# A change to a kernel

A Trainium2 kernel in raw Bass. Each change is traced through the code before it is run; then its result is given, and at the end why.

## The inputs

From the reference program:

~~~python
D_MODEL = 1024
BATCH = 1
SEQ = 256
DEPTH = 2
GRID_W = 64
CTX_LEN = 256
N_EVEN = (DEPTH + 1) // 2
N_ODD = DEPTH // 2
EPS = 1e-6
ROPE_HEAD_DIM = 64
ROPE_FREQS = ROPE_HEAD_DIM // 4
ROPE_BASE = 10000.0
SC_WIDTH = D_MODEL // 2
DA_HEADS = 4
DA_HEAD_DIM = ROPE_HEAD_DIM
DA_V_DIM = 2 * DA_HEAD_DIM
DA_QK_WIDTH = DA_HEADS * 2 * DA_HEAD_DIM
DA_WIDTH = DA_HEADS * DA_V_DIM
Q_BLOCK = 128
EVEN_SPLITS = (SC_WIDTH, 2 * SC_WIDTH, 3 * SC_WIDTH, 3 * SC_WIDTH + DA_QK_WIDTH, 3 * SC_WIDTH + 2 * DA_QK_WIDTH)
EVEN_IN = 3 * SC_WIDTH + 2 * DA_QK_WIDTH + DA_WIDTH
EVEN_OUT = SC_WIDTH + DA_WIDTH
POOL_WINDOWS = (2, 4, 8, 16)
POOL_RADII = tuple(w // 2 for w in POOL_WINDOWS)
POOL_GROUPS = 4
POOL_WIDTH = D_MODEL // 2
POOL_GROUP_DIM = POOL_WIDTH // POOL_GROUPS
RET_HEADS = 4
RET_QK_DIM = ROPE_HEAD_DIM
RET_V_DIM = 2 * RET_QK_DIM
RET_QK_WIDTH = RET_HEADS * RET_QK_DIM
RET_WIDTH = RET_HEADS * RET_V_DIM
RET_CHUNK = 128
ODD_OUT = POOL_WIDTH + RET_WIDTH
TOP_K = 4
def setup_inputs(seed=0):
    out = dict(first_inputs(seed))
    for name, value in second_inputs(seed + 1).items():
        if name != "x":
            out[name + "_2"] = value
    return out
def setup_inputs(seed=0):
    import zlib
    import numpy as np
    out = dict(_drawn_inputs(seed))
    spreads = {}
    factors = {'da_q_norm': 5.52,
     'da_k_norm': 4.811,
     'da_lq1': 7.666,
     'da_lk1': 8.0,
     'da_lq2': 6.449,
     'da_lk2': 8.0,
     'da_subln_g': 2.728,
     'pool_scale': 3.641,
     'ret_gn_g': 6.269,
     'ffn_conv_b': 8.0,
     'g_post_mix_2': 2.937,
     'attn_norm_w_2': 2.945,
     'hgrn_lb_2': 3.703,
     'hgrn_norm_w_2': 6.402,
     'g_post_ffn_2': 4.393,
     'b_router_2': 4.231,
     'b_gu_2': 8.0,
     'b_down_2': 8.0}
    for name, (base, spread) in spreads.items():
        noise = np.random.default_rng([zlib.crc32(name.encode()), seed]).standard_normal(out[name].shape)
        drawn = base * np.exp(spread * noise) if base else spread * noise
        out[name] = __import__('jax').numpy.asarray(drawn.astype(out[name].dtype))
    for name, factor in factors.items():
        out[name] = (out[name] * factor).astype(out[name].dtype)
    return out
~~~

## The kernel

This version passes the check below. Parts that the changes do not touch are left out, as marked.

~~~python
from contextlib import ExitStack
import numpy as np
import concourse.bass as bass
from concourse import mybir
ALU = mybir.AluOpType
ACT = mybir.ActivationFunctionType
AX = mybir.AxisListType
F32 = mybir.dt.float32
I32 = mybir.dt.int32
P = 128
D = 1024
DC = D // P
S = 256
T2 = 512
FFN = 2816
FC = FFN // P
EPS = 1e-6
LAM0 = 0.2
NE = 32
# ... lines 20 to 25 stand in the diff
HC = 32
VEC = [("cin", 16), ("c2", 8), ("mod_b0", 48), ("n1_0", 8), ("n2_0", 8), ("scw", 12), ("qg", 1), ("kg", 1),
       ("lq1", 1), ("lk1", 1), ("lq2", 1), ("lk2", 1), ("subln", 1), ("hlb", 8),
       ("mod_b1", 48), ("mod_b2", 48), ("n1_1", 8), ("n2_1", 8),
       ("pscale", 4), ("decf", 4), ("decb", 4), ("gng", 1),
       ("fcw_0", 66), ("fcw_1", 66), ("fcb_0", 22), ("fcb_1", 22),
       ("gpm", 8), ("gqm", 8), ("anw", 4), ("hnw", 4), ("gpf", 8), ("gqf", 8),
       ("bgu", 512), ("bdn", 256)]
TAB = [("ones", 256), ("eps", 1), ("ident", 128), ("bd64", 128), ("rot", 128), ("cos", 256), ("sin", 256),
       ("tri", 128), ("hmask", 128), ("rbase", 256), ("iota", 2 * CAP), ("bidx", MAXB + 1),
       ("hreset", 256), ("fold4", NE), ("fold", 64)]
LATE = [("lncnt", 512), ("invc", 1024)]
def offsets(spec):
    at, out = 0, {}
    for name, n in spec:
        out[name] = (at, n)
        at += n
    return out, at
VOFF, NV = offsets(VEC)
TOFF, NT = offsets(TAB)
VLATE, TLATE = VOFF["mod_b1"][0], TOFF["tri"][0]
def tables():
    t = {}
    p = np.arange(P)
    t["ident"] = np.eye(P)
    t["ones"] = np.ones((P, 2 * P))
# ... lines 52 to 74 left out
    t["iota"] = np.broadcast_to(np.arange(2 * CAP) % CAP, (P, 2 * CAP))
    t["bidx"] = np.broadcast_to(np.arange(MAXB + 1), (P, MAXB + 1))
# ... lines 77 to 80 left out
    return [np.ascontiguousarray(np.concatenate([np.asarray(t[n], np.float32).reshape(P, w) for n, w in spec], axis=1))
            for spec in (TAB, LATE)]
def program(nc, xin, vec, tab, late, brouter, mod_w, ev_w_in, ev_w_out, od_w_in, od_w_out, pool_w,
            ffn_w_up, ffn_w_down, w_ada, w_in2, w_out2, w_router, w_gu, w_down, out):
    with ExitStack() as ctx:
        def sb(name, shape, dt=F32):
# ... lines 87 to 96 stand in the diff
        modv = sb("modv", [P, 3, 48, 2])
        gsc = sb("gsc", [P, 6, DC, 2])
        cs = sb("cs", [P, DC, 32])
        sel = sb("sel", [P, 64])
        sm = sb("sm", [P, 128])
        brow = sb("brow", [1, NE])
        rows = sb("rows", [P, 2, 256])
        topi = sb("topi", [P, 8], mybir.dt.uint32)
        wr = sb("wr", [P, DC, NE])
        itab = rows.rearrange("p a b -> p (a b)")[:, 0:3 * (MAXB + 1)].bitcast(I32).rearrange("p (r b) -> p r b", r=3)
        bank = [ctx.enter_context(nc.psum_tensor(f"bank{i}", [P, 512], F32)) for i in range(8)]
        def V(name, a=0, b=None):
            at, n = VOFF[name]
            return vecs[:, at + a:at + (n if b is None else b)]
        def V1(name, i=0):
            return V(name, i, i + 1)
        def C(name, a=0, b=None):
            at, n = TOFF[name]
            return tabs[:, at + a:at + (n if b is None else b)]
        ident, ones, bd64, rotm = C("ident"), C("ones", 0, P), C("bd64"), C("rot")
        def late_row(i):
            return xT[:, i, S:T2]
# ... lines 119 to 131 left out
        w_full = [sem(f"w_full{i}") for i in range(RING)]
        w_used = sem("w_used")
        names = {}
        def G(name):
            if name not in names:
                names[name] = sem(name)
            return names[name]
# ... lines 139 to 142 left out
        places = []
        ring_now = [RING]
        ring_use = [[0, -1] for _ in range(RING)]
        def place():
            i = min(range(ring_now[0]), key=lambda i: ring_use[i][1])
            uses, last = ring_use[i]
            ring_use[i] = [uses + 1, len(places)]
            places.append((i, uses, last))
            return i, uses
        def full(eng, key):
            b, n = turn[key]
            eng.wait_ge(bank_full[b], n + 1)
            return bank[b]
# ... lines 156 to 158 left out
        def release(ins, key):
            ins.then_inc(bank_free[turn[key][0]], 1)
# ... lines 161 to 195 left out
        AM = [half(41), half(47)]
        ST = [[big[:, 21 + n // 4, P * (n % 4):P * (n % 4) + P] for n in range(8)],
# ... lines 198 to 200 left out
            q0 = 64 * (hs[0] % 2)
            return tiles[q0:q0 + 64, hs[0] // 2:hs[0] // 2 + len(hs), P * qt:P * qt + P]
        def a2_turned(c):
            return (0, 1, 2, 3) if c < 2 else (0, 1, 4, 5)
        def a2_stat(u):
# ... lines 206 to 215 stand in the diff
        GL = big[:, 6, :]
        LI = big[:, 7, :]
        SI = big[:, 8, :]
        AV = big[:, 9, :]
        AC = big[:, 10, :]
# ... lines 221 to 228 stand in the diff
        posn = big[:, 13, 0:64].rearrange("p (t e) -> p t e", t=2)
        gate = big[:, 13, 64:128].rearrange("p (t e) -> p t e", t=2)
        offt = big[:, 13, 128:128 + MAXB + 1]
        lg = big[:, 13, 192:256].rearrange("p (t e) -> p t e", t=2)
        lr = big[:, 13, 256:320].rearrange("p (t e) -> p t e", t=2)
        msk = big[:, 13, 320:384].rearrange("p (t e) -> p t e", t=2)
        cum = big[:, 13, 384:416]
# ... lines 236 to 244 stand in the diff
                for i in range(4)]
        WSUM = [wring[:, NARROW + 2 + i, :].rearrange("p (t k n) -> p t k n", t=4, k=4) for i in range(2)]
        PART = [[wring[:, NARROW + 4, 768 * i + S * x:768 * i + S * x + S] for x in range(3)] for i in range(2)]
        COUT = [tmp[:, 4:6, :], big[:, 22:24, :]]
        PRODUCTS = {}
        order = 0
        for i in range(NPAIR + 1):
            for name in (("first", "t4", "t2", "t1", "b21", "t3") if i == 0 else
                         ("first", "b22", "t2", "t1", "b21", "t3", "t4")):
# ... lines 254 to 257 left out
        def pair_banks(i, half):
            return [bank[4 * (i % 2) + x][:, 0:half] for x in range(4)]
        PAIR_SLOT = {}
        SUMMED = [(0, 5)] + [(1, part) for part in range(5)] + [(2, 1), (2, 2)]
        at_half = [wring[:, NARROW + i // 2, D * (i % 2):D * (i % 2) + D] for i in range(10)]
        MODW = at_half[0:3]
        LATEW, LATE_SUM = [wring[:, 9, 0:D], wring[:, 9, D:], wring[:, 10, 0:D]], [wring[:, 11, 0:D], wring[:, 11, D:]]
        ACC = [at_half[6:8], at_half[3:5], at_half[5:7], at_half[7:8], at_half[8:9], at_half[9:10],
# ... lines 266 to 272 left out
        MOE = {}
# ... lines 274 to 277 left out
        def _(pe):
            pending = [0]
            def mm(o, l, r, start, stop, inc=None):
                ins = pe.matmul(o, l, r, start=start, stop=stop, skip_group_check=True)
                if inc is not None:
                    ins.then_inc(inc, 1)
                elif pending[0]:
                    ins.then_inc(w_used, 1)
                    pending[0] -= 1
                return ins
            def claim(key, b=None):
                if b is None:
# ... lines 290 to 295 left out
                return bank[b], bank_full[b]
            def slot(src):
                stream.append(src)
                i, uses = place()
                pe.wait_ge(w_full[i], 16 * (uses + 1))
                return wring[:, i, :]
            def done():
                pending[0] += 1
            def stat(key, mat, srcs, waits):
                bk, fl = claim(key)
                for i, s in enumerate(srcs):
                    waits(i)
                    last = i == len(srcs) - 1
                    mm(bk[:, 0:s.shape[-1]], mat, s, i == 0, last, fl if last else None)
            def norm(n):
                T = NORM[n][2]
                stat(("stat", n), ones, [hT[:, c, 0:T] for c in range(DC)],
# ... lines 313 to 324 left out
            def modulation(m, part):
                w = (mod_w[0], mod_w[1], w_ada[0])[m].rearrange("(p t) n -> p t n", t=8)
                bk, fl = claim(("mr", m, part), 7)
                for s in range(4):
                    ws = slot((w[:, 2 * s:2 * s + 2, D * part:D * part + D], 2048)).rearrange("p (k n) -> p k n", k=2)
# ... lines 330 to 335 left out
            def reduce(m, part):
                i = SUMMED.index((m, part))
                ws = ACC[i]
# ... lines 339 to 354 left out
            def project(keys, src, n, T, wait=True, first=0, tok0=0):
                ws = slot(src).rearrange("p (k n) -> p k n", k=8)
# ... lines 357 to 364 left out
            def project_rows(tag, w, c0, n, tiles, cols=range(2)):
                for s in cols:
                    ws = slot(colsrc(w, c0 + 256 * s)).rearrange("p (k n) -> p k n", k=8)
# ... lines 368 to 374 left out
            def contract(tag, w, srcs, T, waits, behind=None, between=None):
                ng = (len(srcs) + 7) // 8
                for pair in range(4):
                    b2 = [claim((tag, 2 * pair + cc)) for cc in range(2)]
                    for g in range(ng):
                        k0, k1 = 8 * g, min(8 * g + 8, len(srcs))
                        ws = slot(colsrc(w, 256 * pair, 256, k0, k1)).rearrange("p (k n) -> p k n", n=256)
# ... lines 382 to 393 left out
            def ffn_seven(l, T):
                n, half = 1 + 2 * l, T // 2
                norm(n)
                own = {}
# ... lines 398 to 538 left out
            def fill(u, held):
                ws = held.rearrange("p (k n) -> p k n", k=8)
# ... lines 541 to 566 left out
            for h in range(4):
                stat(("os", h), ones, [hT[:, h, :]], lambda i: pe.wait_ge(G("o_squared"), h + 1))
# ... lines 569 to 617 left out
            ws = slot((pool_w[0].rearrange("g c d -> c g d"), 512))
# ... lines 619 to 658 left out
            def a_pv(pair):
# ... lines 660 to 663 left out
                for i in range(len(hs)):
                    for kt in range(qt + 1):
                        for u, (bk, fl) in zip(pair, bks):
                            h = A2[u][1][i]
                            q0 = 64 * (h % 2)
                            at = P * (i * (qt + 1) + kt)
# ... lines 670 to 678 left out
            def hgrn_in(h):
# ... lines 680 to 684 left out
                for g in range(4):
                    bk, fl = claim(("dl", h, g))
                    ns = [n for n in (g, g + 4) if n < 7]
                    for n in ns:
                        mm(bk[:, P * (n // 4):P * (n // 4) + P],
# ... lines 690 to 692 left out
            def hgrn_out(h):
# ... lines 694 to 696 left out
                for tt in range(2):
                    mm(bk[:, P * tt:P * tt + P], IR[tt][:, P * h:P * h + P], AM[h % 2][:, P * tt:P * tt + P],
                       tt == 0, False)
                for n in range(1, 8):
                    mm(bk[:, HC * n:HC * n + HC], ST[h % 2][n], QE[h][:, HC * n:HC * n + HC],
# ... lines 702 to 731 left out
            for h in range(4):
                stat(("or2", h), ones, [hT[:, 4 + h, 0:S]], lambda i: freed(pe, ("or", h)))
            contract("wo2", w_out2[0], CAT2, S, lambda k: pe.wait_ge(G("cat2"), k + 1))
            stat("post", ones, [hT[:, c, 0:S] for c in range(DC)], lambda c: freed(pe, ("wo2", c)))
# ... lines 736 to 738 left out
            for i in range(4):
                for q in range(4):
                    ins = mm(bk[NE * q:NE * q + NE, P * i:P * i + P], V("bgu")[:, 4 * q + i::16], ident, i == 0, i == 3)
            ins.then_inc(fl, 1)
            bk, fl = claim("bd")
            for i in range(2):
                for r in range(4):
                    ins = mm(bk[NE * r:NE * r + NE, P * i:P * i + P], V("bdn")[:, 2 * r + i::8], ident, i == 0, i == 1)
# ... lines 747 to 750 left out
            for k in range(DC):
                s = k % 4
                hwait(5, k)
                mm(bk[NE * s:NE * s + NE, 0:S], wr[:, k, :], hT[:, k, 0:S], k < 4, k >= 4, fl if k == DC - 1 else None)
            freed(pe, "lp")
            for tt in range(2):
                bk, fl = claim(("lg", tt))
                mm(bk[:, 0:NE], LP[:, P * tt:P * tt + P], C("fold4"), True, False)
                mm(bk[:, 0:NE], ones[0:1, :], brow[0:1, :], False, True, fl)
            def turn_h2(tt):
                for g in range(2):
                    bk, fl = claim(("h2", tt, g), 6 + g)
                    for i in range(4):
                        ins = pe.transpose(bk[:, P * i:P * i + P], hT[:, 4 * g + i, P * tt:P * tt + P], ident)
# ... lines 765 to 768 left out
            for tt in range(2):
                bk, fl = claim(("rank", tt))
                mm(bk[:, 0:NE], C("tri"), msk[:, tt, :], True, tt == 0, fl if tt == 0 else None)
                if tt:
                    mm(bk[:, 0:NE], ones, msk[:, 0, :], False, True, fl)
            bk, fl = claim("count")
            for tt in range(2):
                mm(bk[:, 0:NE], ones, msk[:, tt, :], tt == 0, tt == 1, fl if tt else None)
# ... lines 777 to 783 stand in the diff
                for r in range(4):
                    ins = mm(bk[NE * r:NE * r + NE, P * tt:P * tt + P], gate[:, tt, :], ident, tt == 0, tt == 1)
            ins.then_inc(fl, 1)
            base = len(stream)
# ... lines 788 to 796 stand in the diff
                if inc is not None:
                    ins.then_inc(inc, 1)
            def halves(bk, i):
                return bk[CAP * i:CAP * i + CAP, :]
            def kchunk(x, k):
                at = P * (k % 4) + CAP * (k // 4)
                return x[:, at:at + CAP]
            def gather(sels, inc):
                pe.wait_ge(G("m_sel"), sels)
# ... lines 806 to 812 stand in the diff
                    ins = pe.transpose(dst[:, P * c:P * c + P], src[:, P * c:P * c + P], ident)
                ins.then_inc(inc, 1)
            def turn_act(hf):
                for c in (2 * hf, 2 * hf + 1):
                    at = 256 * (c // 2) + c % 2
                    ins = pe.transpose(bank[6 + c // 2][:, P * c:P * c + P], AV[:, at:at + 255:2], ident)
                    if c % 2:
                        ins.then_inc(G("m_at"), 1)
            def token_ids(sels, inc):
                pe.wait_ge(G("m_sel"), sels)
                for tt in range(2):
                    xmm(bank[7][0:1, 0:CAP], IDS[:, tt:tt + 1], SEL[:, tt, :], tt == 0, tt == 1,
                        G("m_rows") if tt else inc)
            def bias():
# ... lines 827 to 835 stand in the diff
                            inc = G("m_glu") if q == 1 else G("m_lin")
                        elif t < 7 and q == 3:
                            inc = G("moe_used")
                        elif t == 0 and q == 0:
                            inc = first
                        xmm(halves(bank[4 + q // 2], q % 2), kchunk(XG, t), ws[:, T2 * q:T2 * q + T2], False, t == 7, inc)
            def down(e, n, ss=range(4)):
                for s in ss:
                    if s < 2:
                        pe.wait_ge(G("m_ac"), 2 * n + s - 1)
                    ws = wslot(GUC + s, e).rearrange("p (j n) -> p j n", j=2)
                    for j in range(2):
                        k = 2 * s + j
                        for i in range(2):
                            last = j == 1 and i == 1
                            xmm(halves(bank[6], i), kchunk(AC, k), ws[:, j, T2 * i:T2 * i + T2], k == 0, k == 7,
                                (G("m_y") if s == 3 else G("moe_used")) if last else None)
            def scatter(inc=None, halfway=None):
                for c4 in range(4):
                    if c4 == 2 and halfway:
                        halfway()
                    for i in range(2):
                        c = 4 * i + c4
                        xmm(bank[c // 2][:, S * (c % 2):S * (c % 2) + S],
                            YK[CAP * i:CAP * i + CAP, P * c4:P * c4 + P], SGT[CAP * i:CAP * i + CAP, :],
# ... lines 861 to 866 left out
            nblk = pe.value_load(itab[0:1, 2, MAXB:MAXB + 1], min_val=NE, max_val=MAXB - 1)
            pe.wait_ge(G("m_rows_out"), 1)
            flip(bank[7], XS, 4, G("m_x"))
# ... lines 870 to 872 left out
            gate_up(range(8), 0)
            gather(2, G("moe_used"))
# ... lines 875 to 877 left out
            for i in range(2):
                for r in range(4):
                    of = slice(NE * r, NE * r + NE)
                    xmm(accs[r][:, S * i:S * i + S], BD[of, P * i:P * i + P], GT[of, :], i == 0, True)
# ... lines 882 to 884 left out
            flip(bank[7], XS, 4, G("m_x"))
# ... lines 886 to 888 left out
            pe.wait_ge(G("m_oh"), 2)
            bias()
            down(0, 1, range(2))
            token_ids(3, None)
            down(0, 1, range(2, 4))
# ... lines 894 to 903 stand in the diff
                    pe.wait_ge(G("m_oh"), b + 2)
                    pe.wait_ge(G("m_lin_in"), b + 1)
                pe.wait_ge(G("m_yk"), b)
                scatter(None, banks_read)
                bias()
# ... lines 909 to 915 left out
            flip(bank[7], SGS.rearrange("p t s -> p (t s)"), 2, G("m_gt"))
# ... lines 917 to 920 left out
            for n, c in enumerate((0, 1, 2, 3, 6, 7, 4, 5)):
# ... lines 922 to 925 left out
                mm(bank[4][:, 0:S], ones, hT[:, c, 0:S], n == 0, n == DC - 1, G("fin_stat") if n == DC - 1 else None)
        @block.scalar
        def _(act):
            chain = [0]
            def link(ins):
                chain[0] += 1
                ins.then_inc(G("act_chain"), 1)
                act.wait_ge(G("act_chain"), chain[0])
            def A(o, i, f, **kw):
                return act.activation(o, i, f, **kw)
            def rstd(key, o, n, width):
                bk = full(act, key)
                r = A(o, bk[:, 0:width], ACT.Ln, scale=1.0 / n, bias=C("eps"))
# ... lines 939 to 943 left out
            def norm_root(n, ready):
# ... lines 945 to 947 left out
                for c in range(DC):
                    ready(c)
                    A(hT[:, c, 0:T], xT[:, c, 0:T], ACT.Square).then_inc(G("x_squared"), 1)
# ... lines 951 to 967 left out
            def ffn_seven(l, T):
                half = T // 2
                for i in range(NPAIR + 1):
                    if i < NPAIR:
                        act.wait_ge(G(f"st_prod{l}"), PRODUCTS[i, "first"])
                        if i >= 2:
                            act.wait_ge(G(f"st_c22{l}"), i - 1)
                        A(PART[i % 2][0][:, 0:half], pair_banks(i, half)[0], ACT.Copy).then_inc(G(f"st_p1{l}"), 1)
# ... lines 976 to 985 left out
                    if i < NPAIR:
# ... lines 987 to 992 left out
                        A(COUT[i % 2][:, 0, 0:half], pair_banks(i, half)[0], ACT.Copy).then_inc(G(f"st_c11{l}"), 1)
# ... lines 994 to 1090 left out
            act.dma_start(xT[:, 2:DC, S:T2], late.rearrange("p (k s) -> p k s", s=S)).then_inc(G("late_loaded"), 16)
            link(A(sm[:, 24:32], vecs[:, VOFF["decf"][0]:VOFF["decf"][0] + 8], ACT.Exp))
            link(A(sm[:, 24:32], sm[:, 24:32], ACT.Copy, scale=-1.0))
            def decay(h):
# ... lines 1095 to 1099 left out
                A(EXPB, DISTB, ACT.Exp, scale=sm[:, 28 + h:29 + h]).then_inc(G("decays"), 1)
# ... lines 1101 to 1133 left out
            A(sm[:, 32:36], sm[:, 32:36], ACT.Sigmoid).then_inc(G("lb"), 1)
# ... lines 1135 to 1164 left out
            def a_exp(u):
                qt, hs = A2[u]
                w = P * (qt + 1)
                st = a2_stat(u)
                act.wait_ge(G("a_max"), u + 1)
                for i in range(len(hs)):
                    ins = A(tmp[:, u % 4, w * i:w * i + w], tmp[:, u % 4, w * i:w * i + w], ACT.Exp,
                            bias=st[:, i:i + 1], accum_out=st[:, 4 + i:5 + i])
                ins.then_inc(G("a_exp"), 1)
            def a_copy(u):
# ... lines 1175 to 1177 left out
                release(A(tmp[:, 4 + u % 2, :], bk[:, :], ACT.Copy), ("apt", u))
            def a_take(u):
# ... lines 1180 to 1183 left out
                A(a2_heads(OA_ALL, u), o, ACT.Copy)
                release(A(a2_heads(hT[:, :, S:T2], u), o, ACT.Square), ("ao", u))
            def copy_kdt(h):
# ... lines 1187 to 1189 left out
                release(A(KDT[h % 2], bk[:, 0:S], ACT.Copy), ("kdt", h))
            def take_or(h):
                bk = full(act, ("or", h))
                A(OR[h], bk[:, 0:S], ACT.Copy)
# ... lines 1194 to 1229 left out
            for c in range(DC):
                bk = full(act, ("wo2", c))
                A(Y2[c], bk[:, 0:S], ACT.Copy, scale=pgain[:, c:c + 1])
# ... lines 1233 to 1236 left out
            release(A(BG, bk[:, :], ACT.Copy), "bg")
            bk = full(act, "bd")
            release(A(BD, bk[:, 0:S], ACT.Copy), "bd")
            norm(5, lambda c: act.wait_ge(G("x_mixed"), c + 1))
            bk = full(act, "lp")
            release(A(LP, bk[:, 0:S], ACT.Copy), "lp")
# ... lines 1243 to 1249 stand in the diff
                A(rt[:, 32 * tt:32 * tt + 32], lg[:, tt, :], ACT.Exp, bias=sm[:, 104 + tt:105 + tt]).then_inc(G("gate_exp"), 1)
            take_h2(1)
            bk = full(act, "gt")
            release(A(GT, bk[:, 0:S], ACT.Copy), "gt")
            def take_rows_x(n):
                act.wait_ge(G("m_rows"), n)
                A(XS, bank[7][:, :], ACT.Copy).then_inc(G("m_rows_out"), 1)
            def take_columns(n):
                act.wait_ge(G("m_xn"), n - 2)
                act.wait_ge(G("m_lin"), n - 1)
                A(XG, XN, ACT.Copy).then_inc(G("m_xg"), 1)
            def sig(n):
                act.wait_ge(G("m_glu_in"), n)
                A(SI, GL, ACT.Sigmoid, scale=1.702).then_inc(G("m_sig"), 1)
            def take_act(n):
# ... lines 1265 to 1270 stand in the diff
            act.wait_ge(G("tables"), 2)
            nblk = act.value_load(itab[0:1, 2, MAXB:MAXB + 1], min_val=NE, max_val=MAXB - 1)
# ... lines 1273 to 1284 stand in the diff
            for c in range(6):
                A(hT[:, c, 0:S], bank[c // 2][:, S * (c % 2):S * (c % 2) + S], ACT.Square).then_inc(G("fin_sq_act"), 1)
            act.wait_ge(G("fin_stat"), 1)
            link(A(tmp[:, 0, 0:S], bank[4][:, 0:S], ACT.Ln, scale=1.0 / D, bias=C("eps")))
            A(tmp[:, 0, 0:S], tmp[:, 0, 0:S], ACT.Exp, scale=-0.5).then_inc(G("fin_rstd"), 1)
        @block.vector
        def _(dve):
            chain = [0]
            v = dve
            def link(ins):
                chain[0] += 1
                ins.then_inc(G("dve_chain"), 1)
                dve.wait_ge(G("dve_chain"), chain[0])
            def TT(o, a, b, op):
                return v.tensor_tensor(o, a, b, op)
            def TS(o, a, s1, s2, op0, op1=None):
                return v.tensor_scalar(o, a, s1, s2, op0, op1) if op1 is not None else v.tensor_scalar(o, a, s1, None, op0)
# ... lines 1302 to 1319 left out
            def norm(n):
                T = NORM[n][2]
                dve.wait_ge(G("rstd"), n + 1)
                for c in range(DC):
                    TT(hT[:, c, 0:T], xT[:, c, 0:T], tmp[:, 0, 0:T], MUL).then_inc(G("x_scaled"), 1)
            def residual(tag, m, part, T):
                for c in range(DC):
                    bk = full(dve, (tag, c))
                    for hf in range(T // S):
                        ins = STT(xT[:, c, S * hf:S * hf + S], bk[:, S * hf:S * hf + S],
                                  modv[:, m, 8 * part + c, hf:hf + 1], xT[:, c, S * hf:S * hf + S], MUL, ADD)
# ... lines 1331 to 1333 left out
            def accumulate(m, part, ts=range(8)):
                i = SUMMED.index((m, part))
                for t in ts:
# ... lines 1337 to 1346 left out
            def residual_pair(tag, m, part, pair, T):
                for c in (2 * pair, 2 * pair + 1):
                    bk = full(dve, (tag, c))
                    for hf in range(T // S):
                        ins = STT(xT[:, c, S * hf:S * hf + S], bk[:, S * hf:S * hf + S],
                                  modv[:, m, 8 * part + c, hf:hf + 1], xT[:, c, S * hf:S * hf + S], MUL, ADD)
                    release(ins, (tag, c))
            def weight_sums(l, i):
                at, uses, last = places[PAIR_SLOT[l, i]]
                ws = wring[:, at, :].rearrange("p (k n) -> p k n", k=8)
                b11, b12, b21, b22 = ws[:, 0:4, 0:P], ws[:, 0:4, P:], ws[:, 4:8, 0:P], ws[:, 4:8, P:]
                t1, t2, t3, t4 = (WSUM[i % 2][:, t] for t in range(4))
                dve.wait_ge(w_full[at], 16 * (uses + 1))
# ... lines 1360 to 1457 left out
            TT(sm[0:64, 1:2], V("lq2")[0:64], V("lk2")[0:64], MUL).then_inc(G("lam_prod"), 1)
            TT(sm[:, 32:36], V("hlb", 0, 4), V("hlb", 4, 8), SUB).then_inc(G("lb_diff"), 1)
# ... lines 1460 to 1464 left out
            TS(sm[:, 4:5], sm[:, 2:3], sm[:, 3:4], LAM0, SUB, ADD).then_inc(G("lam"), 1)
# ... lines 1466 to 1483 left out
            def att_max(u):
# ... lines 1485 to 1491 left out
                TS(sm[:, o:o + 2], sm[:, o + 6:o + 8], -0.125, None, MUL).then_inc(G("att_max"), 1)
            def att_p(u):
# ... lines 1494 to 1496 left out
                e0, e1 = tmp[:, 2 * (u % 2), 0:w], tmp[:, 2 * (u % 2) + 1, 0:w]
# ... lines 1498 to 1501 left out
                STT(e0, e0, sm[:, o + 4:o + 5], e1, MUL, SUB).then_inc(G("att_p"), 1)
# ... lines 1503 to 1574 left out
                link(v.tensor_tensor_scan(cs_, C("ones"), RCAT[g], 0.0, MUL, ADD))
# ... lines 1576 to 1593 left out
            TS(sm[:, 36:40], sm[:, 32:36], -1.0, 1.0, MUL, ADD).then_inc(G("lb_rest"), 1)
            norm(4)
            dve.wait_ge(G("lb_rest"), 1)
            for h in range(4):
                freed(dve, ("frg", h))
                TS(KD[h], KE[h], sm[:, 36 + h:37 + h], sm[:, 32 + h:33 + h], MUL, ADD).then_inc(G("forget"), 1)
# ... lines 1600 to 1610 left out
            def gates(h):
# ... lines 1612 to 1616 left out
                TS(sm[:, 120:121], sm[:, 32:33], 1.0, None, MUL).then_inc(G("g_ready"), 1)
            def a_max(u):
                qt, hs = A2[u]
                n, w = len(hs), P * (qt + 1)
                st = a2_stat(u)
# ... lines 1622 to 1629 left out
                TS(st[:, 0:n], st[:, 4:4 + n], -1.0, None, MUL).then_inc(G("a_max"), 1)
            def a_p(u):
                qt, hs = A2[u]
                n, w = len(hs), P * (qt + 1)
                st = a2_stat(u)
# ... lines 1635 to 1637 left out
                TT(t, t, st[:, 0:n].unsqueeze(2).to_broadcast([P, n, w]), MUL).then_inc(G("a_p"), 1)
            def hgrn_states(h):
# ... lines 1640 to 1642 left out
                am, st = AM[h % 2], ST[h % 2]
# ... lines 1644 to 1646 left out
                for n in range(7):
                    bk = full(dve, ("dl", h, n % 4))
                    d = bk[:, P * (n // 4):P * (n // 4) + P]
                    if n == 0:
                        ins = v.tensor_copy(st[1], d)
                    else:
                        ins = STT(st[n + 1], st[n], DECAY(h)[:, n:n + 1], d, MUL, ADD)
# ... lines 1654 to 1658 left out
                TS(sm[:, 121:122], sm[:, 32:33], 1.0, None, MUL).then_inc(G("states"), 1)
# ... lines 1660 to 1691 left out
            for c in range(DC):
                link(TT(Y2[c], Y2[c], tmp[:, 0, 0:S], MUL))
                TT(xT[:, c, 0:S], xT[:, c, 0:S], Y2[c], ADD).then_inc(G("x_mixed"), 1)
            norm(5)
            top = sm[:, 40:56]
            idxf = sm[:, 56:64]
            for tt in range(2):
# ... lines 1699 to 1703 left out
                link(TS(sm[:, 104 + tt:105 + tt], top[:, 8 * tt:8 * tt + 1], -1.0, None, MUL))
                link(v.tensor_copy(idxf, topi[:, 0:8]))
                link(TS(msk[:, tt, :], C("iota", 0, NE), idxf[:, 0:1], None, ALU.is_equal))
                for i in range(1, 4):
                    ins = STT(msk[:, tt, :], C("iota", 0, NE), idxf[:, i:i + 1], msk[:, tt, :], ALU.is_equal, ADD)
# ... lines 1709 to 1712 left out
                TS(sm[:, 122:123], sm[:, 32:33], 1.0, None, MUL).then_inc(G("neg_top"), 1)
# ... lines 1714 to 1721 left out
            link(TS(nb, bk[:, 0:NE], float(CAP), 1.0, ALU.is_gt, ADD))
            for i in range(2, 4):
                ins = STT(nb, bk[:, 0:NE], float(CAP * i), nb, ALU.is_gt, ADD)
# ... lines 1725 to 1727 left out
            freed(dve, "count")
            link(v.tensor_tensor_scan(cum, C("ones", 0, NE), nb, 0.0, MUL, ADD))
            minus_p = C("rbase", 0, 1)
            link(TS(le, cum, minus_p, 0.0, ADD, ALU.is_le))
            link(TT(le2, le, cum, MUL))
            v.tensor_reduce(col[:, 0:1], le, AX.X, ADD)
# ... lines 1734 to 1741 stand in the diff
            TS(itab[:, 1, 0:NE], cum, -1.0, None, ADD)
            link(v.tensor_copy(itab[:, 2, MAXB:MAXB + 1], cum[:, NE - 1:NE]))
            TS(sm[:, 123:124], sm[:, 32:33], 1.0, None, MUL).then_inc(G("tables"), 1)
            for tt in range(2):
                dve.wait_ge(G("gate_exp"), tt + 1)
                link(v.tensor_tensor_reduce(out=gate[:, tt, :], in0=rt[:, 32 * tt:32 * tt + 32], in1=msk[:, tt, :],
                                            scale=1.0, scalar=0.0, op0=MUL, op1=ADD,
                                            accum_out=sm[:, 106 + tt:107 + tt]))
                link(v.reciprocal(sm[:, 108 + tt:109 + tt], sm[:, 106 + tt:107 + tt]))
                link(TS(gate[:, tt, :], gate[:, tt, :], sm[:, 108 + tt:109 + tt], None, MUL))
# ... lines 1752 to 1757 stand in the diff
            def select(e, b):
                for tt in range(2):
                    ins = TS(SEL[:, tt, :], C("iota", 0, CAP), offt[:, bass.ds(b, 1)], posn[:, tt, bass.ds(e, 1)], ADD,
                             ALU.is_equal)
                ins.then_inc(G("m_sel"), 1)
            def one_hot(e):
                one = C("fold").rearrange("p (l e) -> p l e", l=2)[:, :, bass.ds(e, 1)]
                v.tensor_copy(OH, one.to_broadcast([P, 2, CAP])).then_inc(G("m_oh"), 1)
            def gselect(e, b, n):
                for tt in range(2):
                    ins = TS(SGS[:, tt, :], C("iota"), offt[:, bass.ds(b, 1)], posn[:, tt, bass.ds(e, 1)], ADD,
                             ALU.is_equal)
                ins.then_inc(G("m_gs_raw"), 1)
                dve.wait_ge(G("m_gs_raw"), n)
                for tt in range(2):
                    ins = TS(SGS[:, tt, :], SGS[:, tt, :], gate[:, tt, bass.ds(e, 1)], None, MUL)
                ins.then_inc(G("m_gs"), 1)
            def take_x(n):
                dve.wait_ge(G("m_x"), n)
                v.tensor_copy(XG, bank[7][:, :]).then_inc(G("m_xg"), 1)
            def activate(n, e):
                dve.wait_ge(G("m_glu"), n)
                TS(GL, bank[4][:, :], 7.0, None, ALU.min).then_inc(G("m_glu_in"), 1)
                one_hot(e)
                dve.wait_ge(G("m_lin"), n)
                TS(LI, bank[5][:, :], 7.0, -7.0, ALU.min, ALU.max).then_inc(G("m_lin_in"), 1)
# ... lines 1784 to 1788 left out
                TT(AV, LI, SI, MUL).then_inc(G("m_act"), 1)
            def take_ids(n, held):
                dve.wait_ge(G("m_rows"), n + 1)
                if held is not None:
                    dve.wait_ge(G("m_xn"), held)
                v.tensor_copy(ITOK[0:1, :], bank[7][0:1, 0:CAP]).then_inc(G("m_tok"), 1)
            def take_y(n):
                dve.wait_ge(G("m_y"), n)
                v.tensor_copy(YK, bank[6][:, :]).then_inc(G("m_yk"), 1)
            dve.wait_ge(G("tables"), 2)
            nblk = dve.value_load(itab[0:1, 2, MAXB:MAXB + 1], min_val=NE, max_val=MAXB - 1)
            one_hot(0)
            select(0, 0)
            e1 = dve.value_load(itab[0:1, 0, 1:2], min_val=0, max_val=NE - 1)
            dve.wait_ge(G("m_rows"), 1)
            select(e1, 1)
            take_x(1)
            activate(1, e1)
            e2 = dve.value_load(itab[0:1, 0, 2:3], min_val=0, max_val=NE - 1)
# ... lines 1808 to 1811 left out
            with dve.Fori(1, nblk) as b:
                ep = dve.value_load(itab[0:1, 0, bass.ds(b - 1, 1)], min_val=0, max_val=NE - 1)
                en = dve.value_load(itab[0:1, 0, bass.ds(b + 1, 1)], min_val=0, max_val=NE - 1)
                es = dve.value_load(itab[0:1, 0, bass.ds(b + 2, 1)], min_val=0, max_val=NE - 1)
# ... lines 1816 to 1819 left out
                activate(b + 1, en)
                take_ids(b + 2, b)
            fgain = sm[:, 112:120]
            TT(fgain, V("gqf"), modv[:, 2, 40:48, 0], MUL)
            el = dve.value_load(itab[0:1, 0, bass.ds(nblk - 1, 1)], min_val=0, max_val=NE - 1)
# ... lines 1825 to 1832 stand in the diff
                ins = STT(YF[c], bank[c // 2][:, S * (c % 2):S * (c % 2) + S], fgain[:, c:c + 1], tmp[:, 0, 0:S], MUL, MUL)
                if c < DC - 1:
                    ins.then_inc(G("y_final"), 1)
                else:
                    link(ins)
                    TT(xT[:, c, 0:S], xT[:, c, 0:S], YF[c], ADD).then_inc(G("x_last"), 1)
        @block.gpsimd
        def _(pool):
            source = hT.rearrange("p (i c) t -> p i c t", i=2)
            target = XN.rearrange("p (c i s) -> p i c s", c=4, i=2)
            pool.wait_ge(G("tables"), 2)
            nblk = pool.value_load(itab[0:1, 2, MAXB:MAXB + 1], min_val=NE, max_val=MAXB - 1)
            with pool.Fori(1, nblk) as b:
                pool.wait_ge(G("m_tok"), b)
                pool.wait_ge(G("m_xg"), b + 1)
                pool.tensor_tensor(PACE, IDS[0:1, 0:1], IDS[0:1, 1:2], ALU.add)
                for g in range(CAP // 16):
                    _, toks = nc.values_load_multi_w_load_instructions(
                        ITOK[0:1, 16 * g:16 * g + 16], engines=[pool.engine], min_val=0, max_val=S - 1,
                        skip_runtime_bounds_check_because="each is 0 or the number of one token, below S")
                    for i, t in enumerate(toks):
                        s = 16 * g + i
                        ins = pool.tensor_copy(target[:, :, :, s:s + 1], source[:, :, :, bass.ds(t, 1)])
                ins.then_inc(G("m_xn"), 1)
            for c in range(DC - 1):
                pool.wait_ge(G("y_final"), c + 1)
                pool.tensor_tensor(xT[:, c, 0:S], xT[:, c, 0:S], YF[c], ALU.add).then_inc(G("x_final"), 1)
        @block.sync
        def _(sp):
            sp.dma_start(xT[:, :, :], xin).then_inc(G("x_loaded"), 16)
            n0 = MOE["slot0"]
            def load(n, src, w):
                i = places[n][0]
                sp.dma_start(wring[:, i, 0:w] if len(src.shape) == 2 else
                             wring[:, i, 0:w].rearrange("p (k n) -> p k n", k=src.shape[1]),
                             src).then_inc(w_full[i], 16)
            def wait_free(n):
                i, uses, last = places[n]
                if last >= 0:
                    sp.wait_ge(w_used, min(last + 1, n))
                if last == PAIR_SLOT["back", 0]:
                    for part in range(5):
                        full(sp, ("mr", 1, part))
                if last == PAIR_SLOT["back", 1]:
                    full(sp, ("mr", 2, 1))
                    full(sp, ("mr", 2, 2))
            def load_mod(n):
                m, part = SUMMED[n // 8]
                t = n % 8
                if n == 0:
                    sp.wait_ge(w_used, PAIR_SLOT["free"])
                if n == 8:
                    sp.wait_ge(G("st_prod0"), PRODUCTS[NPAIR - 1, "b22"])
                    sp.wait_ge(G("st_out0"), NPAIR)
                if n == 48:
                    sp.wait_ge(G("st_prod1"), PRODUCTS[NPAIR - 1, "b22"])
                    sp.wait_ge(G("st_out1"), NPAIR)
                if n >= 3:
                    sp.wait_ge(G("mod_acc"), summed[n - 2])
                w = (mod_w[0], mod_w[1], w_ada[0])[m].rearrange("(p t) n -> p t n", t=8)
                sp.dma_start(mod_tile(n), w[:, t, D * part:D * part + D]).then_inc(G(f"modw_in{n % 3}"), 16)
            at = PAIR_SLOT["down", 0] + NARROW - 1
            beside = {PAIR_SLOT["out"] + NARROW - 1: range(0, 8), at: range(8, 16), at + 1: range(16, 28),
                      at + 2: range(28, 38), at + 3: range(38, 48), PAIR_SLOT["down", 1] + NARROW - 1: range(48, 56),
                      PAIR_SLOT["down", 1] + NARROW: range(56, 64)}
            for n, (src, w) in enumerate(stream):
                wait_free(n)
                load(n, src, w)
                for k in beside.get(n, ()):
                    load_mod(k)
            def expert(s, e):
# ... lines 1904 to 1921 stand in the diff
            sp.wait_ge(G("stored"), 16 * DC)
def columns(a):
    return np.asarray(a).reshape(-1, P).T
def kernel(**inputs):
    import concourse.bacc as _bacc
# ... lines 1927 to 1964 left out
~~~

## The check

Each version is built for the chip and then run in the instruction-level simulator with its race detector on. The run must end, and the outputs must be finite and agree with the reference within bounds. A version can fail by a data race, a semaphore race, a deadlock, NaN or inf, wrong values, a read of memory that it has not written, or a refusal by the build. The simulator fills memory that was never written with NaN and refuses most reads of bytes that still belong to an earlier tile.

## Change 1, to the kernel above

~~~diff
--- before.py
+++ after.py
@@ -20,6 +20,7 @@
 CAP = 64
 MAXB = S * 4 // CAP + NE
 RING = 12
+AHEAD = 3
 NARROW = 7
 SLOT = 2048
 GUC = 8
@@ -87,10 +88,11 @@
             return ctx.enter_context(nc.sbuf_tensor(name, shape, dt))
         def sem(name):
             return ctx.enter_context(nc.semaphore(name))
-        wring = sb("wring", [P, RING, SLOT])
+        mem = sb("mem", [P, 24 * T2 + RING * SLOT])
+        big = mem[:, 0:24 * T2].rearrange("p (a b) -> p a b", b=T2)
+        wring = mem[:, 24 * T2:].rearrange("p (a b) -> p a b", b=SLOT)
         xT = sb("xT", [P, DC, T2])
         hT = sb("hT", [P, DC, T2])
-        big = sb("big", [P, 24, T2])
         tmp = sb("tmp", [P, 6, T2])
         vecs = sb("vecs", [P, NV])
         tabs = sb("tabs", [P, NT])
@@ -206,10 +208,11 @@
             return sm[:, 8 * (u % 4):8 * (u % 4) + 8]
         def DECAY(h):
             return sm[:, 64 + 8 * h:72 + 8 * h]
-        H2 = big[:, 0:4, :].rearrange("p a b -> p (a b)").rearrange("p (t d) -> p t d", t=2)
+        STAGE_AT = [T2 * 16, T2 * 20, 0]
+        STAGE = [mem[:, at:at + SLOT] for at in STAGE_AT]
         XS = big[:, 4, :]
         XG = big[:, 5, :]
-        XN = big[:, 20, :]
+        XN = XS
         IDS = big[:, 14, 2 * NE + 4:2 * NE + 6]
         PACE = big[0:1, 14, 2 * NE + 6:2 * NE + 7]
         ITOK = rows.rearrange("p a b -> p (a b)")[:, 512 - CAP:512].bitcast(I32)
@@ -221,8 +224,8 @@
         YK = big[:, 11, :]
         SGT = big[:, 12, 0:S]
         SEL = big[:, 12, S:S + 2 * CAP].rearrange("p (t s) -> p t s", t=2)
-        SGS = big[:, 23, 0:4 * CAP].rearrange("p (t s) -> p t s", t=2)
-        OH = big[:, 23, 4 * CAP:6 * CAP].rearrange("p (l s) -> p l s", l=2)
+        SGS = big[:, 15, 0:4 * CAP].rearrange("p (t s) -> p t s", t=2)
+        OH = big[:, 15, 4 * CAP:6 * CAP].rearrange("p (l s) -> p l s", l=2)
         BG = tmp[:, 1, :]
         BD = tmp[:, 2, 0:S]
         GT = tmp[:, 4, 0:S]
@@ -236,9 +239,12 @@
         rt = big[:, 13, 416:512]
         le = big[:, 14, 0:NE]
         le2 = big[:, 14, NE:2 * NE]
-        col = big[:, 14, 2 * NE:2 * NE + 3]
-        diag = big[:, 15, 0:2 * (MAXB + 1)]
+        col = big[:, 14, 2 * NE:2 * NE + 4]
+        ends = big[:, 14, 2 * NE + 8:3 * NE + 8]
+        diag = big[:, 14, 128:128 + 3 * (MAXB + 1)]
         LP = GL[:, 0:S]
+        def h2(tt, g):
+            return xT[:, 4 * tt + 2 * g:4 * tt + 2 * g + 2, S:T2]
         pgain = sm[:, 112:120]
         NPAIR = FC
         HSUM = [wring[:, NARROW + i // 2, 1024 * (i % 2):1024 * (i % 2) + 1024].rearrange("p (k s) -> p k s", k=4)
@@ -777,7 +783,7 @@
             turn_h2(1)
             pe.wait_ge(G("diag"), 1)
             bk, fl = claim("tab")
-            mm(bk[:, 0:2 * (MAXB + 1)], ones, diag, True, True, fl)
+            mm(bk[:, 0:3 * (MAXB + 1)], ones, diag, True, True, fl)
             pe.wait_ge(G("gates"), 1)
             bk, fl = claim("gt")
             for tt in range(2):
@@ -788,9 +794,14 @@
             MOE["slot0"] = base
             for s in range(RING):
                 place()
-            def wslot(s, e):
+            def wslot(s, e, b=None):
                 i, uses, last = places[base + s]
-                pe.wait_ge(w_full[i], e * 16 + 16 * (uses + 1))
+                if s >= AHEAD:
+                    pe.wait_ge(w_full[i], e * 16 + 16 * (uses + 1))
+                elif b is None:
+                    pe.wait_ge(w_full[i], 16 * (uses + 1))
+                else:
+                    pe.wait_ge(G("m_staged"), b * AHEAD + (s + 1 - AHEAD))
                 return wring[:, i, :]
             def xmm(o, l, r, start, stop, inc=None):
                 ins = pe.matmul(o, l, r, start=start, stop=stop, skip_group_check=True)
@@ -806,7 +817,7 @@
                 for tt in range(2):
                     for i in range(2):
                         last = tt == 1 and i == 1
-                        xmm(halves(bank[7], i), SEL[:, tt, :], H2[:, tt, T2 * i:T2 * i + T2], tt == 0, tt == 1,
+                        xmm(halves(bank[7], i).rearrange("p (a b) -> p a b", b=S), SEL[:, tt, :], h2(tt, i), tt == 0, tt == 1,
                             G("m_rows") if last else inc if (tt == 0 and i == 0) else None)
             def flip(dst, src, n, inc):
                 for c in range(n):
@@ -827,9 +838,9 @@
                 for hf, i in ((0, 0), (1, 1), (0, 1), (1, 0)):
                     rows_of = slice(64 * hf, 64 * hf + 64)
                     xmm(halves(bank[4 + hf], i), OH[rows_of, i, :], BG[rows_of, :], True, False)
-            def gate_up(ts, e, first=None):
+            def gate_up(ts, e, first=None, b=None):
                 for t in ts:
-                    ws = wslot(t, e)
+                    ws = wslot(t, e, b)
                     for q in range(4):
                         inc = None
                         if t == 7 and q % 2:
@@ -894,10 +905,10 @@
             with pe.Fori(1, nblk) as b:
                 e = pe.value_load(itab[0:1, 0, bass.ds(b, 1)], min_val=0, max_val=NE - 1)
                 pe.wait_ge(G("m_xg"), b + 1)
-                gate_up(range(2), e, G("moe_used"))
+                gate_up(range(2), e, G("moe_used"), b)
                 pe.wait_ge(G("m_gs"), b)
                 flip(bank[7], SGS.rearrange("p t s -> p (t s)"), 2, G("m_gt"))
-                gate_up(range(2, 8), e)
+                gate_up(range(2, 8), e, None, b)
                 pe.wait_ge(G("m_sgt"), b)
                 token_ids(b + 3, G("moe_used"))
                 def banks_read():
@@ -1243,7 +1254,7 @@
             def take_h2(tt):
                 for g in range(2):
                     bk = full(act, ("h2", tt, g))
-                    release(A(H2[:, tt, T2 * g:T2 * g + T2], bk[:, :], ACT.Copy), ("h2", tt, g))
+                    release(A(h2(tt, g), bk[:, :].rearrange("p (a b) -> p a b", b=S), ACT.Copy), ("h2", tt, g))
             take_h2(0)
             for tt in range(2):
                 act.wait_ge(G("neg_top"), tt + 1)
@@ -1265,6 +1276,16 @@
                 for hf in range(2):
                     act.wait_ge(G("m_at"), 2 * n + hf - 1)
                     A(AC[:, S * hf:S * hf + S], bank[6 + hf][:, S * hf:S * hf + S], ACT.Copy).then_inc(G("m_ac"), 1)
+            def stage(b, nxt, keep):
+                for s in range(AHEAD):
+                    act.wait_ge(G(f"m_stage{s}"), nxt * 16 + 16)
+                act.wait_ge(G("moe_used"), b * RING + AHEAD)
+                A(PACE, IDS[0:1, 0:1], ACT.Copy)
+                for s in range(AHEAD):
+                    i = places[MOE["slot0"] + s][0]
+                    own = 24 * T2 + SLOT * i
+                    A(wring[:, i, :], mem[:, bass.ds(keep * (own - STAGE_AT[s]) + STAGE_AT[s], SLOT)],
+                      ACT.Copy).then_inc(G("m_staged"), 1)
             def take_g(n):
                 act.wait_ge(G("m_gt"), n)
                 A(SGT, bank[7][:, 0:S], ACT.Copy).then_inc(G("m_sgt"), 1)
@@ -1273,12 +1294,18 @@
             take_rows_x(1)
             sig(1)
             take_rows_x(2)
+            e1 = act.value_load(itab[0:1, 0, 1:2], min_val=0, max_val=NE - 1)
+            keep0 = act.value_load(itab[0:1, 2, 0:1], min_val=0, max_val=1)
             take_act(1)
+            stage(0, e1, keep0)
             with act.Fori(1, nblk) as b:
+                nxt = act.value_load(itab[0:1, 0, bass.ds(b + 1, 1)], min_val=0, max_val=NE - 1)
+                keep = act.value_load(itab[0:1, 2, bass.ds(b, 1)], min_val=0, max_val=1)
                 take_g(b)
                 sig(b + 1)
                 take_columns(b + 2)
                 take_act(b + 1)
+                stage(b, nxt, keep)
             take_g(nblk)
             logs()
             act.wait_ge(G("moe_done"), 1)
@@ -1734,8 +1761,15 @@
             link(v.tensor_reduce(col[:, 1:2], le2, AX.X, ALU.max))
             TS(col[:, 0:1], col[:, 0:1], float(NE - 1), None, ALU.min)
             link(TS(col[:, 2:3], col[:, 1:2], minus_p, -float(CAP), ADD, MUL))
+            for st in range(AHEAD):
+                TS(sm[:, 121:122], sm[:, 32:33], 1.0, None, MUL).then_inc(G(f"m_stage{st}"), 16)
+            TS(ends, cum, minus_p, 1.0, ADD, ALU.is_equal).then_inc(G("ends"), 1)
+            dve.wait_ge(G("ends"), 1)
+            link(v.tensor_reduce(col[:, 3:4], ends, AX.X, ADD))
+            link(TS(col[:, 3:4], col[:, 3:4], -1.0, 1.0, MUL, ADD))
+            TS(diag[:, 2 * (MAXB + 1):], C("ident", 0, MAXB + 1), col[:, 3:4], None, MUL)
             TS(diag[:, 0:MAXB + 1], C("ident", 0, MAXB + 1), col[:, 0:1], None, MUL)
-            link(TS(diag[:, MAXB + 1:], C("ident", 0, MAXB + 1), col[:, 2:3], None, MUL))
+            link(TS(diag[:, MAXB + 1:2 * (MAXB + 1)], C("ident", 0, MAXB + 1), col[:, 2:3], None, MUL))
             TS(sm[:, 126:127], sm[:, 32:33], 1.0, None, MUL).then_inc(G("diag"), 1)
             for tt in range(2):
                 TS(IDS[:, tt:tt + 1], minus_p, -1.0, float(P * tt), MUL, ADD)
@@ -1752,6 +1786,7 @@
             TS(sm[:, 125:126], sm[:, 32:33], 1.0, None, MUL).then_inc(G("gates"), 1)
             bk = full(dve, "tab")
             v.tensor_copy(itab[:, 0, :], bk[:, 0:MAXB + 1])
+            v.tensor_copy(itab[:, 2, 0:MAXB], bk[:, 2 * (MAXB + 1):2 * (MAXB + 1) + MAXB])
             release(v.tensor_copy(offt, bk[:, MAXB + 1:2 * (MAXB + 1)]), "tab")
             freed(dve, "tab")
             TS(sm[:, 124:125], sm[:, 32:33], 1.0, None, MUL).then_inc(G("tables"), 1)
@@ -1825,8 +1860,8 @@
             gselect(el, nblk - 1, nblk)
             take_y(nblk)
             dve.wait_ge(G("moe_done"), 1)
-            link(v.tensor_copy(big[:, 19, :], bank[3][:, :]))
-            y = big[:, 19, :].rearrange("p (c s) -> p c s", s=S)
+            link(v.tensor_copy(SI, bank[3][:, :]))
+            y = SI.rearrange("p (c s) -> p c s", s=S)
             TT(hT[:, 6:8, 0:S], y, y, MUL).then_inc(G("fin_sq_dve"), 1)
             dve.wait_ge(G("fin_rstd"), 1)
             for c in range(DC):
@@ -1904,18 +1939,29 @@
                 if s < GUC:
                     return w_gu[0, e, P * s:P * s + P, :]
                 return w_down[0, e, 256 * (s - GUC):256 * (s - GUC) + 256, :].rearrange("(p j) n -> p j n", p=P)
+            def expert_at(s, e):
+                return (w_gu[0, bass.ds(e, 1), P * s:P * s + P, :].rearrange("a p n -> p (a n)") if s < GUC else
+                        w_down[0, bass.ds(e, 1), 256 * (s - GUC):256 * (s - GUC) + 256, :].rearrange(
+                            "a (p j) n -> p j (a n)", p=P))
             for s in range(RING):
                 wait_free(n0 + s)
                 load(n0 + s, expert(s, 0), SLOT)
+            sp.wait_ge(G("x_mixed"), DC)
+            for s in range(AHEAD):
+                sp.dma_start(STAGE[s], expert(s, 1)).then_inc(G(f"m_stage{s}"), 16)
             sp.wait_ge(G("tables"), 1)
-            with sp.Fori(1, NE) as e:
+            with sp.Fori(1, NE - 1) as e:
                 c = sp.value_load(itab[0:1, 1, bass.ds(e - 1, 1)], min_val=0, max_val=MAXB - 2)
-                for s in range(RING):
+                for s in range(AHEAD, RING):
                     sp.wait_ge(G("moe_used"), c * RING + (s + 1))
-                    src = (w_gu[0, bass.ds(e, 1), P * s:P * s + P, :].rearrange("a p n -> p (a n)") if s < GUC else
-                           w_down[0, bass.ds(e, 1), 256 * (s - GUC):256 * (s - GUC) + 256, :].rearrange(
-                               "a (p j) n -> p j (a n)", p=P))
-                    load(n0 + s, src, SLOT)
+                    load(n0 + s, expert_at(s, e), SLOT)
+                for s in range(AHEAD):
+                    sp.wait_ge(G("m_staged"), c * AHEAD + (s + 1))
+                    sp.dma_start(STAGE[s], expert_at(s, e + 1)).then_inc(G(f"m_stage{s}"), 16)
+            c = sp.value_load(itab[0:1, 1, NE - 2:NE - 1], min_val=0, max_val=MAXB - 2)
+            for s in range(AHEAD, RING):
+                sp.wait_ge(G("moe_used"), c * RING + (s + 1))
+                load(n0 + s, expert(s, NE - 1), SLOT)
             for c in range(DC):
                 sp.wait_ge(G("x_final") if c < DC - 1 else G("x_last"), c + 1 if c < DC - 1 else 1)
                 sp.dma_start(out[P * c:P * c + P, :], xT[:, c, 0:S]).then_inc(G("stored"), 16)
~~~

### Trace

1. Hunks in order.
- `AHEAD = 3`.
- `big` and `wring` become views of one tensor `mem`.
- `STAGE` covers big rows 16-19, 20-23 and 0-3. `H2` becomes `h2` in the upper half of `xT`. `XN = XS` (row 4).
- `SGS` and `OH` move to row 15. `col` grows to 4, `ends` is new, `diag` moves to row 14.
- The PE "tab" matmul widens. `wslot` waits on `m_staged` for s < 3. `gather` and `take_h2` use 3-D views.
- ACT gains `stage`, which writes `PACE` and the wring slots of s = 0-2, and two value loads per loop trip.
- DVE increments `m_stage0..2` by 16, builds `ends` and the keep row, and the final copy goes to `SI`.
- SP preloads `STAGE` and its expert loop is split.

2. Layout sums. MAXB = 1024/64 + 32 = 48. Row 14 holds `le` and `le2` 0-63, `col` 64-67, `IDS` 68-69, `PACE` 70, `ends` 72-103 and `diag` 128-274. Row 15 holds `SGS` 0-255 and `OH` 256-383. Nothing overlaps. The tab output is 147 fp32 columns, inside one bank. itab row 2 spans columns 98-146 with nblk at 146, and the new copy fills only 98-145.

3. Is keep right? `TS(ends, cum, minus_p, 1.0, ADD, ALU.is_equal)` is 1 where cum = p+1, meaning block p ends an expert. `col[:,3]` becomes 1 minus that sum, so keep = 1 when block p+1 has the same expert. Each dependent DVE step is linked or waited (`ends`, then `link`, `link`). The keep copy comes before the second `tables` increment on the same engine. Correct.

4. Is `h2` equivalent? `xT[:, 4*tt+2*g : +2, S:T2]` is 2x256 = 512 columns, the same 512 features as before. Output and input both have shape [.,2,256]. Writes pass through bank release after `turn_h2`. The late tables lay there; their listed users belong to earlier layers, though some of those lines are left out. Nothing printed conflicts.

5. `XN = XS`. Pool trip 1 waits for `m_xg` >= 2, given by the second `take_x`, which waits for `m_x` from the last flip of XS. Pool trip b+1 waits for `m_xg` b+2, which ACT gives after reading XN. Each reuse is closed.

6. `moe_used` for `stage(b)`: the wait is 12b+3. Before block b the count is 12b-1. The first matmul gives 12b, and t0, t1, t2 give +1, +2, +3. Slots 0-2 are therefore fully read before being overwritten. In block 0 the t0-t2 increments give 3. Good.

7. `m_staged`: `stage(0)` gives 1, 2, 3. PE block 1 waits for 3 + (s+1-3) = 1, 2, 3. SP trip e = 1 has c = last block of expert 0 and waits for 3c+1 to 3c+3, so `stage(c)` has read expert 1 before expert 2 lands. A middle trip has the same form. The last SP loop trip e = 30 stages expert 31.

8. `m_stage`: 16 from DVE, 16 for expert 1 and 30x16 from the loop make 512. `stage(nblk-1)` has nxt = min(32, 31) = 31 and waits for 31*16+16 = 512. It is met.

9. Can SP and PE lock each other? SP trip e waits for up to 12c+12, which is the first matmul of block c+1. That matmul needs `m_staged` 3c+1, so `stage(c)`, so expert e in STAGE, loaded at the end of trip e-1. No cycle. After the loop SP loads slots 3-11 of expert 31, and `wslot` waits for 16*(31+uses+1). Consistent.

10. Is the mixed increment of `m_stage` a semaphore race? DVE's +16 and the first DMA's +16 are not ordered with each other. ACT waits for `tables` >= 2 before any stage, so DVE's part is already in. With e1 = 1 the wait is 32 and needs both. With e1 = 0 the wait is 16, guaranteed by DVE, and keep0 = 1 means STAGE is not read. The DMA could reach 16 on its own first, so a strict detector may object. This remains a weaker doubt.

11. STAGE preload: SP waits for `x_mixed` >= 8, which follows all `wo2` evacuations and the Y2 reads. The printed MoE names no longer use rows 0-3 or 16-23. YF's location is left out.

12. `PACE` has a second writer. Pool: `pool.tensor_tensor(PACE, IDS[0:1, 0:1], IDS[0:1, 1:2], ALU.add)`. ACT: `A(PACE, IDS[0:1, 0:1], ACT.Copy)`. Both write the same word, row 14 column 70, partition 0. What orders them?
- Trip 1: Pool waits for `m_tok` 1 and `m_xg` 2. `m_tok` 1 follows `token_ids(3, None)` on PE, behind `down(0, 1, range(2))`, which needs `m_ac` 2. So Pool is behind `take_act(1)`. ACT's PACE write comes after `take_act(1)` in `stage(0)`, and its only waits are `m_stage` and `moe_used` >= 3. Pool waits on nothing ACT signals after PACE, and ACT has waited on nothing from Pool.
- Middle trip b: ACT's `take_columns(b+2)` waits for `m_xn` b, so Pool's trip-b write is before. It then gives `m_xg` b+2 before `stage(b)`. Pool trip b+1 needs `m_xg` b+2 and `m_tok` b+1. The latter comes from `take_ids(b+2, b)` on PE's `token_ids(b+3)` inside block b. Neither depends on `m_staged`, which is what follows the ACT write.

The Trainium skill's overview says engines run in parallel and synchronize only through semaphores, so the two writes are unordered on every trip.

13. Could `m_staged` close it indirectly? PE block b+1 waits for it, and its results reach Pool only in trip b+2. Pool trip b+1 still stands unordered against `stage(b)`. The last ACT write, `stage(nblk-1)`, has no Pool trip after it. The finding holds for all earlier ones, starting with `stage(0)` against Pool trip 1.

14. Weighing: counts, layout and progress all close. The unordered PACE writes from ACT and Pool exist in every run, whatever the routing. The mixed `m_stage` increments are a lesser possibility that depends on e1 and the detector's strictness. The forecast is a data race on `PACE`.

Verdict before the run: it fails with a data race (chance of passing: 22 in 100).

### Result

The version failed with a data race.

~~~text
RaceCondition: Single-core race (core 0)
WRITE(sm) without proper synchronization with prior op WRITE(sm) which is DVE instruction #1182, but this WRITE is only synchronized with DVE instructions through #1181.
Prior Instruction I-8726 : DVE TensorScalarPtr out=[dt.float32@sm_set+121:[[128, 128], [1, 1]]] in=[dt.float32@sm_set+32:[[128, 128], [1, 1]], 1] op0=AluOpType.mult reverse0=False op1=AluOpType.bypass reverse1=False apply_transpose=False is_tensor_scalar_addr=False is_scalar_tensor_tensor=False is_tensor_tensor_scan=False negate_second_output=False  update:S[m_stage0]+=16
Current Instruction I-8727 : DVE TensorScalarPtr out=[dt.float32@sm_set+121:[[128, 128], [1, 1]]] in=[dt.float32@sm_set+32:[[128, 128], [1, 1]], 1] op0=AluOpType.mult reverse0=False op1=AluOpType.bypass reverse1=False apply_transpose=False is_tensor_scalar_addr=False is_scalar_tensor_tensor=False is_tensor_tensor_scan=False negate_second_output=False  update:S[m_stage1]+=16
~~~

## Trying a fix

The message names two consecutive DVE instructions, I-8726 and I-8727. Both write `sm` column 121; the first adds 16 to `m_stage0`, the second to `m_stage1`. They are passes 0 and 1 of the new `for st in range(AHEAD)` loop. DVE is known complete only through #1181, while the earlier write is #1182, so nothing orders the two; pass 2 repeats the slip. A repair needs a wait after each marker. Two neighbours lack order too: the STAGE preload adds to `m_stage` without following the marker; and ACT and Pool both write `PACE`. SP should wait for the marker, with the markers moved before `norm(5)` to keep the preload early, and ACT needs its own word.

~~~diff
--- before.py
+++ after.py
@@ -216,4 +216,5 @@
         IDS = big[:, 14, 2 * NE + 4:2 * NE + 6]
         PACE = big[0:1, 14, 2 * NE + 6:2 * NE + 7]
+        ACT_PACE = big[0:1, 14, 2 * NE + 7:2 * NE + 8]
         ITOK = rows.rearrange("p a b -> p (a b)")[:, 512 - CAP:512].bitcast(I32)
         GL = big[:, 6, :]
@@ -1281,5 +1282,5 @@
                     act.wait_ge(G(f"m_stage{s}"), nxt * 16 + 16)
                 act.wait_ge(G("moe_used"), b * RING + AHEAD)
-                A(PACE, IDS[0:1, 0:1], ACT.Copy)
+                A(ACT_PACE, IDS[0:1, 0:1], ACT.Copy)
                 for s in range(AHEAD):
                     i = places[MOE["slot0"] + s][0]
@@ -1720,4 +1721,7 @@
                 link(TT(Y2[c], Y2[c], tmp[:, 0, 0:S], MUL))
                 TT(xT[:, c, 0:S], xT[:, c, 0:S], Y2[c], ADD).then_inc(G("x_mixed"), 1)
+            for st in range(AHEAD):
+                TS(sm[:, 121:122], sm[:, 32:33], 1.0, None, MUL).then_inc(G(f"m_stage{st}"), 16)
+                dve.wait_ge(G(f"m_stage{st}"), 16)
             norm(5)
             top = sm[:, 40:56]
@@ -1762,6 +1766,4 @@
             TS(col[:, 0:1], col[:, 0:1], float(NE - 1), None, ALU.min)
             link(TS(col[:, 2:3], col[:, 1:2], minus_p, -float(CAP), ADD, MUL))
-            for st in range(AHEAD):
-                TS(sm[:, 121:122], sm[:, 32:33], 1.0, None, MUL).then_inc(G(f"m_stage{st}"), 16)
             TS(ends, cum, minus_p, 1.0, ADD, ALU.is_equal).then_inc(G("ends"), 1)
             dve.wait_ge(G("ends"), 1)
@@ -1949,4 +1951,5 @@
             sp.wait_ge(G("x_mixed"), DC)
             for s in range(AHEAD):
+                sp.wait_ge(G(f"m_stage{s}"), 16)
                 sp.dma_start(STAGE[s], expert(s, 1)).then_inc(G(f"m_stage{s}"), 16)
             sp.wait_ge(G("tables"), 1)
~~~

Each marker now completes before the next writes column 121, and the preload's increment follows the marker's, so waits for 16 on DVE and ACT are safe. Totals on `m_stage` stay 512. `ACT_PACE` takes row 14 column 71, between `PACE` at 70 and `ends` at 72. The markers wait on nothing from SP, so no cycle arises. The remaining risk is a hidden fault in the staging copies or in left-out users of the STAGE rows. Chance of passing: 70 in 100.

The patched version passed the check.

The run confirms that the reported race is gone; it was not run on a chip. The first two waits order the three markers, which removes the reported fault; no stored value changes. "A repair needs a wait after each marker" is too strong: three separate columns would do, and the third wait parts no pair of markers. SP's wait gives up some freedom of the preload, which must now follow the markers too. No run tested that wait or `ACT_PACE` alone, so neither neighbour is proven to have been a fault.

## Why change 1 failed

The deciding rule comes from the message: a Vector write over the bytes of an earlier Vector write needs a wait or an explicit drain between them, and queue order does not count. Before the change, the column's only printed writer was the marker for `states`; linked Vector instructions, such as the `link` on `col[:, 2:3]`, stand between it and the new loop. The loop put three writers in a row with no link between them.

On a chip the reported pair does no harm that the code shows. Each instruction stores the same value, `sm[:, 32:33]` times 1.0, and no printed line reads column 121. Only the checker objects.

The trace in hindsight. The forecast was right that the version fails with a data race, but by a wrong cause: step 12 chose ACT against Pool on `PACE`. Step 8 counted the `m_stage` increments ("16 from DVE") and no step looked at where the carrying instructions write; step 3 checked only the chain after them.

The `PACE` pair of steps 12 and 13 stands on the printed waits, but no run showed it. The patched version does not have it, because ACT writes its own word there.

On the doubt of step 10: in the patched version SP waits for the marker's 16 before it issues the preload, so the preload's increment comes after the one that a wait for 16 counts. Steps 4 and 11 rested partly on left-out lines; the pass shows no fault there.

To carry over. When dummy instructions are added in a loop only to carry semaphore increments, check their output addresses: repeated Vector writes to one column with neither a wait nor an explicit drain between them are reported as a race, even when the values are equal. Check likewise whether another engine writes the same scratch word.
